# A change to a kernel

A Trainium2 kernel in Tile. Each change is traced through the code before it is run; then its result is given, and at the end why.

## The inputs

From the reference program:

~~~python
D_MODEL = 2048
BATCH = 1
SEQ = 256
DEPTH = 2
GRID_W = 64
N_MIXERS = 2
HEAD_DIM = 128
A_HEADS = 16
A_KV_HEADS = 4
ROPE_THETA = 10000.0
A_Q_BLOCK = 128
A_QKV_WIDTH = (A_HEADS + 2 * A_KV_HEADS) * HEAD_DIM
B_GROUPS = ((128, 1), (512, 4), (2048, 16))
B_HEADS_PER_GROUP = 8
B_Q_BLOCK = 64
B_WIDTH = len(B_GROUPS) * B_HEADS_PER_GROUP * HEAD_DIM
B_QKV_WIDTH = 3 * B_WIDTH
REL_BUCKETS = 32
REL_MAX_DISTANCE = 1024
D_FF = 5632
CONV_WIDTH = 3
EPS = 1e-6
NEG_INF = -1e30
N_A_LAYERS = (DEPTH + 1) // 2
N_B_LAYERS = DEPTH // 2
kernel_name = "hybrid_axial_gqa_dilated_convffn_encoder"
_drawn_inputs = setup_inputs
def setup_inputs(seed: int = 0) -> dict:
    key = jax.random.key(seed)
    ks = jax.random.split(key, 16)
    f32 = jnp.float32
    nrm = lambda k, shape, sc: jax.random.normal(k, shape, f32) * sc
    return {
        "x": jax.random.normal(ks[0], (BATCH, SEQ, D_MODEL), f32),
        "a_w_qkv": nrm(ks[1], (N_A_LAYERS, D_MODEL, A_QKV_WIDTH), D_MODEL ** -0.5),
        "a_w_o": nrm(ks[2], (N_A_LAYERS, A_HEADS * HEAD_DIM, D_MODEL), (A_HEADS * HEAD_DIM) ** -0.5),
        "a_q_gain": 1.0 + nrm(ks[3], (N_A_LAYERS, HEAD_DIM), 0.02),
        "a_k_gain": 1.0 + nrm(ks[4], (N_A_LAYERS, HEAD_DIM), 0.02),
        "b_w_qkv": nrm(ks[5], (N_B_LAYERS, D_MODEL, B_QKV_WIDTH), D_MODEL ** -0.5),
        "b_w_o": nrm(ks[6], (N_B_LAYERS, B_WIDTH, D_MODEL), B_WIDTH ** -0.5),
        "rel_bias": nrm(ks[7], (REL_BUCKETS, len(B_GROUPS) * B_HEADS_PER_GROUP), 0.5),
        "mix_norm": 1.0 + nrm(ks[8], (DEPTH, D_MODEL), 0.02),
        "ffn_norm": 1.0 + nrm(ks[9], (DEPTH, D_MODEL), 0.02),
        "w_up": nrm(ks[10], (DEPTH, D_MODEL, 2 * D_FF), D_MODEL ** -0.5),
        "conv_w": nrm(ks[11], (DEPTH, CONV_WIDTH, 2 * D_FF), CONV_WIDTH ** -0.5),
        "conv_b": nrm(ks[12], (DEPTH, 2 * D_FF), 0.01),
        "w_down": nrm(ks[13], (DEPTH, D_FF, D_MODEL), D_FF ** -0.5),
        "final_norm": 1.0 + nrm(ks[14], (D_MODEL,), 0.02),
    }
def setup_inputs(seed=0):
    import zlib
    import numpy as np
    out = dict(_drawn_inputs(seed))
    spreads = {}
    factors = {'a_q_gain': 8.0,
     'a_k_gain': 8.0,
     'mix_norm': 8.0,
     'conv_b': 5.507,
     'final_norm': 21.625,
     'ffn_norm': 4.929,
     'rel_bias': 3.565}
    for name, (base, spread) in spreads.items():
        noise = np.random.default_rng([zlib.crc32(name.encode()), seed]).standard_normal(out[name].shape)
        drawn = base * np.exp(spread * noise) if base else spread * noise
        out[name] = __import__('jax').numpy.asarray(drawn.astype(out[name].dtype))
    for name, factor in factors.items():
        out[name] = (out[name] * factor).astype(out[name].dtype)
    return out
~~~

## The kernel

This version passes the check below. Parts that the changes do not touch are left out, as marked.

~~~python
from contextlib import ExitStack
from functools import partial
import concourse.bass as bass
import concourse.tile as tile
from concourse import mybir
from concourse._compat import with_exitstack
F32 = mybir.dt.float32
F32R = mybir.dt.float32r
AF = mybir.ActivationFunctionType
ALU = mybir.AluOpType
AX = mybir.AxisListType
P = 128
D = 2048
NT = 256
NKT = D // P
EPS = 1e-6
NPAIR = 11
NROW = 32 * NPAIR
HALVES = ((0, 6), (6, 11))
SCALE = 128.0 ** -0.5
NRAW, NHL = 4, 4
AHEAD = 60
UP = 2, 4, 6, 8
MIX = (0, 1), (0, 2), (1, 1), (1, 2)
MIX_ORDER = (1, 0), (2, 0), (3, 0), (1, 1), (2, 1), (0, None), (3, 1)
EVEN = range(0, 16, 2)
UP_ORDER = (1, 0), (2, 0), (3, 0), (0, None), (1, 1), (2, 1), (3, 1)
NWARM = 11
QC = [(q, c) for q in range(4) for c in range(4)]
BY_POOL, BY_ACT, BY_DVE = QC[:7], QC[7:13], QC[13:]
@with_exitstack
def tile_encoder(ctx: ExitStack, tc: tile.TileContext, x, xT, w_a, w_ao, q_gain, k_gain, w_b, w_bo,
                 rel_bias, gains, w_up, conv, w_down, final_norm, rope, ident_c, onehot, out):
    nc = tc.nc
    PS = bass.MemoryType.PSUM
    cpool = ctx.enter_context(tc.tile_pool(name="cpool", bufs=1))
    hpool = ctx.enter_context(tc.tile_pool(name="hpool", bufs=1))
    spool = ctx.enter_context(tc.tile_pool(name="spool", bufs=1))
    small = ctx.enter_context(tc.tile_pool(name="small", bufs=2))
    accp = ctx.enter_context(tc.tile_pool(name="accp", bufs=4, space=PS))
    psp = ctx.enter_context(tc.tile_pool(name="psp", bufs=4, space=PS))
    dpool = ctx.enter_context(tc.tile_pool(name="dpool", bufs=1, space=bass.MemoryType.DRAM))
    ident = cpool.tile([P, P], F32, name="ident")
    gain = cpool.tile([P, 4, NKT], F32, name="gain")
    nhalf = cpool.tile([P, 8], F32, name="nhalf")
    act0 = cpool.tile([P, 8], F32, name="act0")
    nc.gpsimd.memset(nhalf, -0.5)
    nc.scalar.dma_start(gain, gains)
    nc.scalar.activation(act0, nhalf, AF.Copy)
    nc.gpsimd.dma_start(ident, ident_c)
    h = hpool.tile([P, 2, D], F32, name="h")
    small.tile([P, 8], F32, name="space", bufs=1)
    uid = [0]
    def nm(s):
        uid[0] += 1
        return f"{s}_{uid[0]}"
    def ps_tile():
        return psp.tile([P, 512], F32, tag="ps", name=nm("ps"))
    turn = [0]
    def copy(o, i):
        turn[0] ^= 1
        if turn[0]:
            nc.scalar.activation(o, i, AF.Copy)
        else:
            nc.vector.tensor_copy(o, i)
    pending, spare, beside = [], [], []
    def start(gen):
        if next(gen, StopIteration) is not StopIteration:
            pending.append(gen)
    def step(mid=False):
        if mid:
            beside[:] = [g for g in beside if next(g, StopIteration) is not StopIteration]
            return
        while pending:
            if next(pending[0], StopIteration) is not StopIteration:
                return
            pending.pop(0)
        if spare and next(spare[0], StopIteration) is StopIteration:
            spare.pop(0)
    def drain(keep=0):
        while len(pending) > keep or beside:
            step(True)
            if len(pending) > keep:
                step()
    extra, count = [None], [0]
    def raw_tile():
        count[0] += 1
        if extra[0] and count[0] % 3 == 0:
            pool, tags = extra[0]
            tags.append(tags.pop(0))
            return pool.tile([P, 2, 512], F32, tag=tags[0], name=nm("raw"), bufs=2 if len(tags) == 1 else 1)
        return spool.tile([P, 2, 512], F32, tag="raw", name=nm("raw"), bufs=NRAW)
    newest, evac = [None], [None]
    def of_m(x, m):
        return x[m] if isinstance(x, tuple) else x[:, m * P:(m + 1) * P]
    def feed(accs, lhs, kg, wap, first, last, by_m=False, pieces=1, mid=None, begun=()):
        raws, w = [], 2048 // pieces
        for i in range(max(pieces, 2)):
            if pieces < 4 or i % 2 == 0:
                raws.append(raw_tile())
            w = min(w, 1024)
            r = raws[-1].rearrange("p a c -> p (a c)")
            k = i % 2 if pieces == 4 else 0
# ... lines 104 to 106 left out
        def mms(order):
            for m, kt in order:
                (wh, wl), j = hls[kt // 2], kt % 2
                xh, xl = lhs[4 * kg + kt][:2]
                st, sp = first and kt == 0 and m not in begun, last and kt == 3
                xh, xl = of_m(xh, m), of_m(xl, m)
                nc.tensor.matmul(accs[m], xh, wh[:, j, :], start=st, stop=False)
                nc.tensor.matmul(accs[m], xh, wl[:, j, :], start=False, stop=False)
                nc.tensor.matmul(accs[m], xl, wh[:, j, :], start=False, stop=sp)
        hls = []
        for s in range(2):
            wh = spool.tile([P, 2, 512], F32R, tag="wh", name=nm("wh"), bufs=NHL)
            wl = spool.tile([P, 2, 512], F32R, tag="wl", name=nm("wl"), bufs=NHL)
# ... lines 120 to 132 left out
    def new_acc():
        return [accp.tile([P, 512], F32, tag="acc", name=nm("acc")) for _ in range(2)]
    def project(w, n, lhs, kgs, by_m=False):
        accs = new_acc()
        for i, kg in enumerate(kgs):
            end = i == len(kgs) - 1
            feed(accs, lhs, kg, w[n, kg], i == 0, end, by_m and end)
        return accs
    def fast_unit(acc, pick, wap0, wap1, begun, end, spot):
        def load(wap, i):
            r = raw_tile()
            nc.sync.dma_start(r.rearrange("p a c -> p (a c)"), wap[:, i * 1024:(i + 1) * 1024])
            return r
# ... lines 146 to 148 left out
        for i, (q, r) in enumerate(((1, b11), (2, b21), (3, b22), (5, t1), (7, b12), (6, t2), (4, t4))):
            wh = spool.tile([P, 2, 512], F32R, tag="wh", name=nm("wh"), bufs=NHL)
            wl = spool.tile([P, 2, 512], F32R, tag="wl", name=nm("wl"), bufs=NHL)
# ... lines 152 to 157 left out
            for j in range(2):
                st = q not in begun and j == 0
                sp = q in end and j == 1
                a, b = (x[j] if isinstance(x, tuple) else x[:, j] for x in (xh, xl))
                nc.tensor.matmul(acc[q], a, wh[:, j], start=st, stop=False)
                nc.tensor.matmul(acc[q], a, wl[:, j], start=False, stop=False)
                nc.tensor.matmul(acc[q], b, wh[:, j], start=False, stop=sp)
            begun.add(q)
            if spot is not None:
                step(i % 2 == 0)
    def fold(acc, n0, n1, one, two):
        def hs(m, n):
            return h[:, m, n * 512:(n + 1) * 512]
# ... lines 171 to 185 left out
    def pair(wd, ns, lhs, order, spot, folds, post, hurry=0, ready=None):
        (a2, a4), (a3, a8) = new_acc(), new_acc()
        acc, begun = {2: a2, 3: a3, 4: a4, 8: a8}, set()
        sides = [a2, a4], [a3, a8]
        fasts = [kg for kg, side in order if side is None]
        added = []
        def finish(side):
            add_residual(sides[side], ns[side])
            added.append(side)
        def closing():
            yield from fold(acc, *ns, *folds())
            for side in range(2 if post else 0):
                yield
                while side not in added:
                    yield
                post(ns[side])
        for i, (kg, side) in enumerate(order):
            while ready is not None and kg not in ready:
                step()
            if side is None:
                if kg == fasts[0]:
                    while beside:
                        step(True)
                    while ready is not None and "u" not in ready:
                        step()
                    acc.update({q: ps_tile() for q in (1, 5, 6, 7)})
                later = {s for _, s in order[i + 1:]}
                end = [q for q, s in ((1, None), (5, None), (6, None), (7, None), (2, 0), (4, 0), (3, 1))
                       if not later & {None, s}]
                fast_unit(acc, lhs[-1 - kg], wd[ns[0], kg], wd[ns[1], kg], begun, end, spot)
                if kg == fasts[-1]:
                    beside.append(closing())
                    if 0 not in later:
                        finish(0)
                continue
            mine = ((2, 4), (3, 8))[side]
            end = not any(s in (side, None) for _, s in order[i + 1:])
            feed(sides[side], lhs, kg, wd[ns[side], kg], not begun.issuperset(mine), end,
                 begun=[m for m in range(2) if mine[m] in begun])
            begun.update(mine)
# ... lines 226 to 230 left out
    def project_last(w, n, lhs, kgs, first_done, last_done):
# ... lines 232 to 235 left out
        for kg in kgs[-2:]:
            hls = []
            for i in range(2):
                raw = raw_tile()
                wh, wl = (spool.tile([P, 2, 512], F32R, tag=t, name=nm(t), bufs=NHL) for t in ("wh", "wl"))
# ... lines 241 to 246 left out
        def mms(o, m, cols, kg, hls, first, last):
            for kt in range(4):
                (wh, wl), j = hls[kt // 2], kt % 2
                xh, xl = lhs[4 * kg + kt][:2]
                xh, xl = of_m(xh, m), of_m(xl, m)
                nc.tensor.matmul(o, xh, wh[:, j, cols], start=first and kt == 0, stop=False)
                nc.tensor.matmul(o, xh, wl[:, j, cols], start=False, stop=False)
                nc.tensor.matmul(o, xl, wh[:, j, cols], start=False, stop=last and kt == 3)
# ... lines 255 to 282 left out
    def split_in_order(hi, lo, src):
        tc.keep_in_program_order(nc.scalar.activation(hi, src, AF.Copy))
        tc.keep_in_program_order(nc.vector.tensor_tensor(lo, src, hi.bitcast(F32), ALU.subtract))
    def split(hi, lo, src):
        if lo is None:
            copy(hi, src)
            return
        nc.scalar.activation(hi, src, AF.Copy)
        nc.vector.tensor_tensor(lo, src, hi.bitcast(F32), ALU.subtract)
    def split_scaled(hi, lo, src, sc):
        nc.scalar.activation(hi, src, AF.Copy, scale=sc)
        if lo is None:
            return
        nc.vector.scalar_tensor_tensor(lo, src, sc, hi.bitcast(F32), ALU.mult, ALU.subtract)
    def mm3(o, lhsT, rhs, ls, rs, start, stop):
        (lh, ll), (rh, rl) = lhsT, rhs
        if ll is None:
            nc.tensor.matmul(o, lh[ls], rh[rs], start=start, stop=stop)
            return
        nc.tensor.matmul(o, lh[ls], rh[rs], start=start, stop=False)
        nc.tensor.matmul(o, lh[ls], rl[rs], start=False, stop=False)
        nc.tensor.matmul(o, ll[ls], rh[rs], start=False, stop=stop)
    def pair_tile(pool, shape, tag, bufs=1, whole=False):
        if whole:
            return pool.tile(shape, F32, tag=tag + "h", name=nm(tag), bufs=bufs), None
        return tuple(pool.tile(shape, F32R, tag=tag + c, name=nm(tag + c), bufs=bufs) for c in "hl")
    def new_hT(kt):
        t = hpool.tile([P, 2 * NT], F32R, tag=f"x{kt}", name=nm("xh"))
        return t[:, :NT], t[:, NT:], t
    def pair_slot(kt, shape, dt=F32, name="pr"):
        return hpool.tile(shape, dt, tag=f"a{kt // 2}", name=nm(name))
    def new_slots(kts):
        slots = {}
        for kt in kts[::2]:
            t = slots["t", kt] = pair_slot(kt, [P, 4, NT], F32R, "a")
            for j in range(2):
                slots[kt + j] = t[:, 2 * j], t[:, 2 * j + 1]
        return slots
    def sumsq_cols(ss, n, junk):
        for m in range(2):
            nc.scalar.activation(junk(), h[:, m, n * 512:(n + 1) * 512], AF.Square,
                                 accum_out=ss[:, m, n:n + 1])
    def quad_tile(pool, tag, bufs=1):
        return pool.tile([P, 4, 8, 32], F32, tag=tag, name=nm("quad"), bufs=bufs)
    def wide_tile(pool, tag, bufs=1):
        return pool.tile([P, 8, P], F32, tag=tag, name=nm("wide"), bufs=bufs)
    def quad_T(quad, at, src):
        nc.vector.transpose(quad[:, :, at, :], src.rearrange("p (x c t) -> p c x t", c=4, t=32))
    def quad_move(o, quad, qcs=QC):
        for q, c in qcs:
            nc.gpsimd.tensor_copy(o[32 * c:32 * c + 32, :, 32 * q:32 * q + 32],
                                  quad[32 * q:32 * q + 32, c])
    def block_T(o, s, b, g):
        rows, cols = slice(32 * g, 32 * g + 32), slice(32 * b, 32 * b + 32)
        nc.vector.transpose(o[cols].rearrange("p a (m t) -> p a m t", m=2)[:, :, :, rows],
                            s[rows].rearrange("p m (a c) -> p a m c", c=P)[:, :, :, cols])
    next_space = [None]
    def quad_place(o, quad, which, pool):
        for i in which:
            q, c = QC[i]
            dst, src = o[32 * c:32 * c + 32, :, 32 * q:32 * q + 32], quad[32 * q:32 * q + 32, c]
            if i in pool:
                nc.gpsimd.tensor_copy(dst, src)
            else:
                nc.scalar.activation(dst, src, AF.Copy)
    def late_transpose(hT, n, g, pool, tag, new_quad):
        def put(kt, src):
            hT[kt] = new_hT(kt)
            split_scaled(*hT[kt][:2], src, gain[:, g, kt:kt + 1])
# ... lines 352 to 384 left out
    def rsqrt_mean(dst, ss, n, eps=EPS):
        w = ss.shape[-1]
        ms = small.tile([P, w], F32, tag="ms", name=nm("ms"))
        nc.vector.tensor_scalar(ms, ss, 1.0 / n, eps, op0=ALU.mult, op1=ALU.add)
        nc.gpsimd.tensor_tensor(dst, ms, nhalf[:, :w], ALU.pow)
    warm = spool.tile([P, 2, 512], F32R, tag="wl", name="warm", bufs=NHL)
    nc.vector.memset(warm[:, 0, :].bitcast(F32), 0.0)
    wps = ps_tile()
    for _ in range(NWARM):
        nc.tensor.matmul(wps, warm[:, 0, :P], warm[:, 0, :], start=True, stop=True)
    def finish_rstd(ss):
        tot = small.tile([P, 2], F32, tag="tot", name=nm("tot"))
        nc.vector.tensor_reduce(tot, ss, axis=AX.X, op=ALU.add)
        rstd = small.tile([P, 2], F32, tag="rstd", name=nm("rstd"))
        rsqrt_mean(rstd, tot, D)
        return rstd
    def add_residual(accs, n):
        for m in range(2):
            hs = h[:, m, n * 512:(n + 1) * 512]
            nc.vector.tensor_tensor(hs, accs[m], hs, ALU.add)
    def new_ss():
        return small.tile([P, 2, 4], F32, tag="ss", name=nm("ss"))
    def junk_of(pool):
        return lambda: pool.tile([P, 512], F32, tag="junk", name=nm("junk"))
    def load_taps(l):
        cr = spool.tile([P, 3, P], F32, tag="cr", name=nm("cr"), bufs=1)
        cw = spool.tile([P, NROW], F32, tag="cw", name=nm("cw"), bufs=1)
        rows = conv[l].rearrange("b o (r c) -> (b o r) c", c=P)
        nc.gpsimd.dma_start(cr[:, 0:2, :], rows[0:2 * P].rearrange("(a p) c -> p a c", p=P))
        nc.gpsimd.dma_start(cr[:NROW - 2 * P, 2, :], rows[2 * P:NROW])
        def turn():
            yield
            t = ps_tile()
            for a in range(3):
                w = min(P, NROW - a * P)
                nc.tensor.transpose(t[:, a * P:a * P + w], cr[:w, a, :], ident[:w, :w])
            nc.vector.tensor_copy(cw, t[:, :NROW])
        return cw, turn()
    def evac_scaled(pool, accs, rstd, bufs=2):
        o = pool.tile([P, 2, 512], F32, tag="stg", name=nm("stg"), bufs=bufs)
        for m in range(2):
            evac[0] = nc.scalar.activation(o[:, m, :], accs[m], AF.Copy, scale=rstd[:, m:m + 1])
        return o
    def sums_begun(lhs, kg, r, st, wait=0):
        for _ in range(wait):
# ... lines 430 to 443 left out
    def sums_made(lhs, kg, at, st, picks):
        own = [pair_slot(at + 2 * i, [P, 4, 2, P], F32R, "s") for i in range(2)]
        split_in_order(*own, st.rearrange("p i (j t) -> p i j t", j=2))
        pick = {q: tuple(tuple(lhs[4 * kg + b + j][i][:, m * P:(m + 1) * P] for j in range(2)) for i in range(2))
                for q, b, m in ((1, 0, 0), (2, 2, 0), (4, 2, 1))}
        for q, i in ((5, 0), (6, 1), (7, 2), (3, 3)):
            pick[q] = own[0][:, i], own[1][:, i]
        picks[kg] = pick
    def sums(lhs, kg, at, r, st, picks):
        yield from sums_begun(lhs, kg, r, st)
        sums_made(lhs, kg, at, st, picks)
    def up_pair(w, ns, lhs, order, picks, junk, fold_tile, first_done):
        (a2, a4), (a3, a8) = new_acc(), new_acc()
        acc, begun = {2: a2, 3: a3, 4: a4, 8: a8}, set()
        sides = (a2, a4), (a3, a8)
        tt = nc.vector.tensor_tensor
        for i, (kg, side) in enumerate(order):
            later = {s for _, s in order[i + 1:]}
            if side is None:
                acc.update({q: ps_tile() for q in (1, 5, 6, 7)})
                end = [q for q, s in ((1, None), (5, None), (6, None), (7, None), (2, 0), (4, 0), (3, 1))
                       if not later & {None, s}]
                fast_unit(acc, picks[kg], w[ns[0], kg], w[ns[1], kg], begun, end, None)
            else:
                mine = ((2, 4), (3, 8))[side]
                feed(sides[side], lhs, kg, w[ns[side], kg], not begun.issuperset(mine),
                     not later & {side, None}, begun=[m for m in range(2) if mine[m] in begun])
                begun.update(mine)
            if 0 in begun or not begun >= {1, 2} or later & {0, None}:
                continue
            begun.add(0)
            a, t = junk(), fold_tile()
            v, w_ = t[:, 0], t[:, 1]
# ... lines 477 to 488 left out
    def ffn(l, hT, ss_in, cw, g_next, last, side=None):
        with tc.tile_pool(name=nm("fpool"), bufs=1) as fp:
            junk = junk_of(fp)
            next_space[0] = fp, ("quad", 2), ("cv", 1)
            quad_tile(fp, "quad", 2)
            wide_tile(fp, "cv")
            fp.tile([P, 6, 2, P], F32R, tag="sx", name=nm("sx"), bufs=2)
            drain(1)
            step()
            rstd = finish_rstd(ss_in)
            part = small.tile([P, 2], F32, tag="part", name=nm("part"), bufs=1)
            hTn, ss = {}, new_ss()
            fins = []
            def fin(c0, c1):
                return fins[c0 // 512][:, c0 % 512:(c1 - 1) % 512 + 1]
            def load_fin():
                for n in range(4):
                    fins.append(hpool.tile([P, 512], F32, tag=f"x{n}", name=nm("fin")))
                    nc.gpsimd.dma_start(fins[n], final_norm[n * 512:(n + 1) * 512].partition_broadcast(P))
            def tap(n, j, i):
                k = 16 * n + 4 * (0, 2, 1, 3)[i] + j
                return cw[:, k:k + 1]
            def u_tile(i):
                return fp.tile([P, 4 * 2 * 129], F32, tag=f"u{i}", name=nm("u"))
            us = []
            def spot(i):
                return u_tile(i)[:, :1024].rearrange("p (a c) -> p a c", a=2)
            def folds():
                return [fp.tile([P, 2, 512], F32, tag=t, name=nm("fold")) for t in ("stg", "st")]
            def st_tile():
                return fp.tile([P, 2, 512], F32, tag="st", name=nm("fold"))
            def new_us():
                us[:] = [u_tile(i).rearrange("p (j m t) -> p j m t", j=4, m=2) for i in range(3)]
                for u in us:
                    nc.gpsimd.memset(u[:, :, 0, P:], 0.0)
            def halves(v):
                return v.rearrange("p (m t) -> p m t", m=2)
            def conv(blk):
                n, u, c = blk
                for j in range(4):
                    tc.keep_in_program_order(nc.scalar.activation(
                        halves(c[:, j]), u[:, j, :, :P], AF.Identity, bias=tap(n, j, 3), scale=tap(n, j, 1)))
                    if j == 1:
                        yield
                flat = u.rearrange("p j m t -> p j (m t)")
                for j in range(4):
                    cj = halves(c[:, j])
                    for i, o in ((0, 0), (2, 1)):
                        nc.vector.scalar_tensor_tensor(cj, halves(flat[:, j, o:o + NT])[:, ::-1], tap(n, j, i), cj,
                                                       ALU.mult, ALU.add)
                    if j == 1:
                        yield
            def turned(s, u, at_once=False):
                quad = quad_tile(fp, "quad", 2)
                for m in range(2):
                    quad_T(quad, slice(m, 8, 2), s[:, m])
                def move(i, put):
                    q, c = QC[i]
                    put(u[32 * c:32 * c + 32, :, :, 32 * q:32 * q + 32],
                        quad[32 * q:32 * q + 32, c].rearrange("p (j m) t -> p j m t", m=2))
                for i in range(0, 16, 2):
                    move(i, nc.gpsimd.tensor_copy)
                if not at_once:
                    yield
                for i in range(1, 16, 2):
                    move(i, partial(nc.scalar.activation, func=AF.Copy))
            def gate_gen(accs, blk, value):
                s = evac_scaled(fp, accs, rstd, 1)
                yield
                yield from turned(s, blk[1])
                if value is not None:
                    for _ in range(1 if blk[0] not in UP else 4 if value[5] // 4 - 1 in fast else 3):
                        yield
                    with tc.issue_after(evac[0].ins):
                        nc.scalar.activation(value[3], value[3], AF.Silu)
                    yield from product(value)
            def product(value):
                n, u, cv, cg, _, _ = value
                yield from conv((n, u, cv))
                nc.vector.tensor_tensor(cv, cg, cv, ALU.mult)
            def value_gen(accs, blk, gate, last):
                s = evac_scaled(fp, accs, rstd, 1)
                yield
                if gate[0] + 1 in (p for _, p in HALVES):
                    yield from turned(s, blk[1], True)
                    yield
                    yield from conv(gate)
                    nc.scalar.activation(gate[2], gate[2], AF.Silu)
                    yield
                    yield from act_split(last)
                    return
                yield from turned(s, blk[1])
                wait = 5 if last is None or gate[0] + 1 in UP else 4 if gate[0] in UP else 2
                if gate[0] + 1 in UP and last is not None and last[5] // 4 in fast:
                    for _ in range(wait):
                        yield
                    wait = 1
                if last is not None:
                    for _ in act_split(last):
                        yield
                        wait -= 1
                    wait -= 1
                for _ in range(max(wait, 1)):
                    yield
                yield from conv(gate)
            def act_split(value):
                slots, k0 = value[4:]
                cv = value[2]
                if k0 // 4 in fast:
                    slots[-1 - k0 // 4], *parts = combined(cv, k0)
                    if hf == 1:
                        plain_too(k0, 20 + 2 * fast.index(k0 // 4), *parts)
                    ready.add(k0 // 4)
                    yield
                    return
                slots.update(new_slots(range(k0, k0 + 4)))
                for j in range(4):
                    hi, lo = slots[k0 + j]
                    tc.keep_in_program_order(nc.scalar.activation(hi, cv[:, j, :], AF.Copy))
                    nc.vector.tensor_tensor(lo, cv[:, j, :], hi.bitcast(F32), ALU.subtract)
                    if j == 1:
                        yield
                ready.add(k0 // 4)
            def combined(cv, k0):
                v = cv.rearrange("p (b j) (m t) -> p b j m t", b=2, m=2)
                st = fp.tile([P, 4, 2, P], F32, tag="quad", name=nm("st"), bufs=2)
                a11, a21, a12, a22 = v[:, 0, :, 0], v[:, 0, :, 1], v[:, 1, :, 0], v[:, 1, :, 1]
# ... lines 616 to 618 left out
                sx = fp.tile([P, 6, 2, P], F32R, tag="sx", name=nm("sx"), bufs=2)
# ... lines 620 to 627 left out
            def plain_too(k0, spot, v, sx):
                c = pair_slot(spot, [P, 2, 2, P], F32R, "c")
                split_in_order(c[:, 0], c[:, 1], v[:, 0, :, 1])
                for kt in range(4):
                    b, j = divmod(kt, 2)
                    one = (sx[:, 4, j], sx[:, 5, j]) if b else (c[:, 0, j], c[:, 1, j])
                    slots[k0 + kt] = (sx[:, b, j], one[0]), (sx[:, 2 + b, j], one[1])
            def flush(value):
                yield
                yield from product(value)
                ready.add("u")
                yield
                yield
                yield from act_split(value)
            def next_u():
                us.append(us.pop(0))
                return us[0]
# ... lines 645 to 647 left out
            for hf, (p0, p1) in enumerate(HALVES):
# ... lines 649 to 653 left out
                for p in range(p0, p1):
                    k0 = 4 * (p - p0)
                    cg = fp.tile([P, 4, NT], F32, tag="cg", name=nm("cg"))
                    cv = fp.tile([P, 4, NT], F32, tag="cv", name=nm("cv"))
                    gate, value = (p, next_u(), cg), (NPAIR + p, next_u(), cv, cg, slots, k0)
                    def gate_done(accs, gate=gate, last_value=last_value):
                        gen = gate_gen(accs, gate, last_value)
                        if gate[0] in UP:
                            next(gen)
                            beside.append(gen)
                        else:
                            start(gen)
                    first = partial(sums, hT, 0, 16, cg, cv, picks)
                    if p == p0 and hf == 1:
                        sums_made(hT, 0, 16, early[1], picks)
                    if p == 0:
# ... lines 670 to 672 left out
                    else:
                        gate_done(project(w_up[l], p, hT, kgs))
                        va = project(w_up[l], NPAIR + p, hT, kgs)
                    extra[0] = fp, ["raw2"]
                    start(value_gen(va, value, gate, last_value))
                    last_value = value
                    if p == 1 and side is not None:
                        spare.append(side())
                start(flush(last_value))
                def post(n):
                    if hf == 1 and last:
                        for m in range(2):
                            hs = h[:, m, n * 512:(n + 1) * 512]
                            nc.scalar.activation(junk(), hs, AF.Square, accum_out=ss[:, m, n:n + 1])
                            nc.gpsimd.tensor_tensor(hs, hs, fin(n * 512, (n + 1) * 512), ALU.mult)
                        if n == 2:
                            nc.vector.tensor_reduce(part, ss[:, :, :3], axis=AX.X, op=ALU.add)
                            nc.vector.tensor_scalar(part, part, 1.0 / D, EPS, op0=ALU.mult, op1=ALU.add)
                    elif hf == 1:
                        sumsq_cols(ss, n, junk)
                        start(late_transpose(hTn, n, g_next, fp, "cg", lambda: quad_tile(fp, "quad", 2)))
                def done(accs, n):
                    add_residual(accs, n)
                    post(n)
                def square_into(hs, sc):
                    nc.vector.scalar_tensor_tensor(junk()[:, :hs.shape[-1]], hs, 1.0, hs, ALU.mult, ALU.mult,
                                                   accum_out=sc)
                def root(sc, base):
                    ms = small.tile([P, 1], F32, tag="ms", name=nm("ms"))
                    nc.vector.tensor_scalar(ms, sc, 1.0 / D, base, op0=ALU.mult, op1=ALU.add)
                    r = small.tile([P, 1], F32, tag="rstd", name=nm("rstd"))
                    nc.gpsimd.tensor_tensor(r, ms, nhalf[:, :1], ALU.pow)
                    return r
                outv = out.rearrange("(p m) c -> m p c", m=2)
                def put(m, c0, c1, how, r):
                    hs = h[:, m, c0:c1]
                    if how == "fin":
                        nc.vector.scalar_tensor_tensor(hs, hs, r, fin(c0, c1), ALU.mult, ALU.mult)
                    elif how == "act":
                        nc.scalar.activation(hs, hs, AF.Copy, scale=r)
                    else:
                        nc.vector.tensor_scalar(hs, hs, r, None, op0=ALU.mult)
                def send(m, c0, c1, eng):
                    eng.dma_start(outv[m, :, c0:c1], h[:, m, c0:c1])
                def first_out(acc):
                    hs = h[:, 0, 1536:]
                    nc.vector.tensor_tensor(hs, acc, hs, ALU.add)
                    square_into(hs, ss[:, 0, 3:4])
                    r = root(ss[:, 0, 3:4], part[:, 0:1])
                    put(0, 1536, 2048, "fin", r)
                    put(0, 0, 1024, "act", r)
                    put(0, 1024, 1536, "act", r)
                    send(0, 0, 1024, nc.sync)
                    send(0, 1024, 2048, nc.sync)
                def last_out(acc, parts):
                    hs = h[:, 1, 1536:]
                    nc.vector.tensor_tensor(hs, acc, hs, ALU.add)
                    s2 = small.tile([P, 2], F32, tag="s2", name=nm("s2"), bufs=1)
# ... lines 731 to 733 left out
                    base = small.tile([P, 1], F32, tag="base", name=nm("base"), bufs=1)
# ... lines 735 to 754 left out
                if hf == 0:
                    for ns in (0, 1), (2, 3):
                        if ns[0] == 2:
                            early = [fp.tile([P, 4, NT], F32, tag=t, name=nm(t)) for t in ("cg", "cv")]
# ... lines 759 to 784 left out
        return hTn, ss
    def out_proj(w, slots, kgs, late, g_next, junk, pool, tag, new_quad, cuts=(), units=None):
        hTn, ss = {}, new_ss()
        def post(n):
            sumsq_cols(ss, n, junk)
            start(late_transpose(hTn, n, g_next, pool, tag, new_quad))
        def done(accs, n):
            add_residual(accs, n)
            post(n)
# ... lines 794 to 809 left out
    def recombined(kg, slots, own, tmp):
# ... lines 811 to 829 left out
        slots[-1 - kg] = pick
    def evac_split(pool, accs, rstd, whole=None):
        hi, lo = pair_tile(pool, [P, 2, 512], "v") if whole is None else (whole, None)
        for m in range(2):
            split_scaled(hi[:, m, :], lo if lo is None else lo[:, m, :], accs[m], rstd[:, m:m + 1])
        return hi, lo
# ... lines 836 to 848 left out
    def heads_T_dve(o, s, pool, tag):
        hi, lo = o
        t = hi if lo is None else pool.tile([P, 4, NT], F32, tag=tag, name=nm("tT"))
        for b in range(4):
            if b:
                yield
            for g in range(4):
                block_T(t, s, b, g)
        if lo is not None:
            split(hi, lo, t)
    def mixer_a():
        with tc.tile_pool(name="apool", bufs=1) as ap:
# ... lines 861 to 863 left out
            rp = ap.tile([P, 2, 2, P], F32, tag="pTh", name="rp", bufs=4)
            gbs = ap.tile([P, 4, P], F32, tag="pTl", name="gbs", bufs=4)
            tabs = {}
            rstd = []
            def tables():
                nc.sync.dma_start(rp, rope)
                for i, (nme, g) in enumerate((("k", k_gain), ("q", q_gain))):
                    gb = gbs[:, i, :]
                    nc.sync.dma_start(gb, g.partition_broadcast(P))
                    ct = ap.tile([P, 2, P], F32, name="ct_" + nme)
                    st = ap.tile([P, 2, P], F32, name="st_" + nme)
# ... lines 875 to 882 left out
            def load_xT(n):
                xt = ap.tile([P, 4, NT], F32, tag=("qTh", "qTl", "vh", "vl")[n], name=nm("xt"))
                def load(j0, j1):
                    nc.sync.dma_start(xt[:, j0:j1, :], xT[:, 4 * n + j0:4 * n + j1, :])
                def prep(j):
                    kt = 4 * n + j
                    hT[kt] = new_hT(kt)
                    split_scaled(*hT[kt][:2], xt[:, j, :], gain[:, 0, kt:kt + 1])
# ... lines 891 to 896 left out
                def mid(i):
                    if i < 3:
                        load(i + 1, i + 2)
                    prep(i)
                return mid
            def load_x(n):
                nc.sync.dma_start(h[:, :, n * 512:(n + 1) * 512],
                                  x[:, n * 512:(n + 1) * 512].rearrange("(p m) c -> p m c", m=2))
                sumsq_cols(ss_in, n, junk)
# ... lines 906 to 919 left out
            def qk_post(accs, which, keep, scale=1.0, spread=False):
                s = evac_scaled(ap, accs, rstd[0], 1)
                ct, st = tabs[which]
                ssq = small.tile([P, 8], F32, tag="ssq", name=nm("ssq"))
                r = small.tile([P, 8], F32, tag="rqk", name=nm("rqk"), bufs=3)
                ro = ap.tile([P, 2, 512], F32, tag="ro", name=nm("ro"))
                t2 = ap.tile([P, 2, 512], F32, tag="t2", name=nm("t2"))
# ... lines 927 to 952 left out
            def k_gen(accs):
                keep = []
                yield from qk_post(accs, "k", keep)
                ro, rk = keep
                yield
                for m in range(2):
                    kv = ro[:, m, :].rearrange("p (a c) -> p a c", a=4)
                    nc.vector.tensor_tensor(kv, kv, rk[:, 4 * m:4 * m + 4, None].to_broadcast([P, 4, P]),
                                            ALU.mult)
                yield
                yield from heads_T_dve(kT, ro, ap, "t2")
# ... lines 964 to 967 left out
            def attend(g, accs):
                keep = []
                yield from qk_post(accs, "q", keep, SCALE, g > 0)
                ro, rq = keep
                rqv = rq.rearrange("p (m a) -> p m a", m=2)
                qT = pair_tile(ap, [P, 4, NT], "qT")
                yield
                beside.append(weigh(g, ro, rq, rqv, qT))
            def weigh(g, ro, rq, rqv, qT):
# ... lines 977 to 979 left out
                for i in range(4):
# ... lines 981 to 985 left out
                    mx = small.tile([P, 2], F32, tag="mx", name=nm("mx"), bufs=3)
# ... lines 987 to 992 left out
                    l = small.tile([P, 2], F32, tag="l", name=nm("l"), bufs=3)
# ... lines 994 to 1023 left out
            def new_pT():
                return pair_tile(ap, [P, 4, P], "pT", 4)
            def turn_pair(i, prs):
                quad = pair_slot(16 + i, [P, 4, 8, 32], name="quad")
                for j in range(2):
                    yield
                    quad_T(quad, slice(4 * j, 4 * j + 4), prs[j].rearrange("p m c -> p (m c)"))
                return quad
            def by_transfer(g, i, prs):
                quad = yield from turn_pair(i, prs)
                there = dpool.tile([P, 4, 256], F32, tag="there", name=nm("there"), bufs=3)
# ... lines 1035 to 1046 left out
                def pTs():
                    for j in range(2):
                        pT = new_pT()
                        split_in_order(*(t.rearrange("p x (q t) -> p q x t", q=4) for t in pT),
                                       o[:, :, 4 * j:4 * j + 4, :])
                        yield pT
                yield from times_v(g, i, pTs())
            def by_copies(g, i, prs):
                quad = yield from turn_pair(i, prs)
                o = pair_slot(20 + i, [P, 8, P], name="wide")
                quad_move(o, quad)
                for _ in range(3):
                    yield
                def pTs():
                    for j in range(2):
                        pT = new_pT()
                        split_in_order(*pT, o[:, 4 * j:4 * j + 4])
                        yield pT
                yield from times_v(g, i, pTs())
            def by_identity(g, i, prs):
                def pTs():
                    for j in range(2):
                        t = ps_tile().rearrange("p (x c) -> p x c", c=P)
                        for m in range(2):
                            for kt in range(2):
                                nc.tensor.transpose(t[:, 2 * m + kt, :], prs[j][:, m, kt * P:(kt + 1) * P], ident)
                        pT = new_pT()
                        split(*pT, t)
                        yield pT
# ... lines 1076 to 1082 left out
    scr = dpool.tile([24, 1024], F32, name="scr")
    def bias_lines():
        oc, oh, ln = (pair_slot(kt, [P, 1024], dt, t) for kt, t, dt in ((22, "oc", F32), (20, "oh", F32R), (14, "ln", F32)))
        nc.gpsimd.dma_start(oc, onehot)
        rb = small.tile([P, 24], F32, name="rb", bufs=1)
# ... lines 1088 to 1091 left out
        rh, rl = (small.tile([P, 24], F32R, name=t, bufs=1) for t in ("rh", "rl"))
# ... lines 1093 to 1103 left out
    def mixer_b(hT, ss_in):
        with tc.tile_pool(name="bpool", bufs=1) as bp:
# ... lines 1106 to 1112 left out
            btg = bp.tile([P, 2, 4, P], F32, tag="btg", name="btg")
            def lines(first, start, n=4):
                return bass.AP(tensor=scr.tensor, offset=scr.offset + first * 1024 + start - (P - 1),
                               ap=[[1, P], [1024, n], [1, P]])
            def biases(hf, g):
                if g == 0:
                    bt0 = [bp.tile([P, 2, 2, NT], F32, tag=f"e{n}", name=nm("bt0")) for n in range(2)]
# ... lines 1120 to 1131 left out
            def tmp():
                return bp.tile([P, 4, NT], F32, tag="pT", name=nm("tmp"), bufs=2)
            def fold_tile():
                return bp.tile([P, 2, 512], F32, tag="vh", name=nm("fold"))
            cw, turn = load_taps(1)
            allp = slice(None)
            for hf in range(2):
                nmx = small.tile([P, 3, 8], F32, tag="nmx", name=nm("nmx"))
                lsum = small.tile([P, 3, 8], F32, tag="lsum", name=nm("lsum"))
                nmv = nmx.rearrange("p g (m a) -> p g m a", m=2)
                probs = []
                e = small.tile([P, 3, 8], F32, tag="e", name=nm("e"))
                def heads(o, s):
                    hi, lo = o
                    t = hi if lo is None else bp.tile([P, 4, NT], F32, tag="vl", name=nm("tT"))
# ... lines 1147 to 1158 left out
                def k_gen(accs, kT):
                    ks = evac_scaled(bp, accs, rstd)
                    yield
                    yield from heads(kT, ks)
                def s_gen(g, accs, kT, bts, nmx=nmx, lsum=lsum, nmv=nmv, probs=probs, e=e):
# ... lines 1164 to 1169 left out
                    W = NT if g == 0 else P
                    for i in range(4):
# ... lines 1172 to 1177 left out
                        lg = bp.tile([P, 2, NT], F32, tag="lg", name=nm("lg"), bufs=2)
# ... lines 1179 to 1199 left out
                    mn = small.tile([P, 8], F32, tag="mn", name=nm("mn"))
# ... lines 1201 to 1210 left out
                def value_stage(hf=hf, probs=probs, e=e, vs=vs):
# ... lines 1212 to 1226 left out
                    def place(quad, n):
                        o = wide_tile(bp, ("kTh", "kTl", "qTh", "qTl")[n])
                        if hf == 1 and n > 1:
                            quad_place(o, quad, range(16), EVEN)
                        else:
                            quad_move(o, quad)
                        if n < 2:
                            for i in range(2):
                                turned[0, 2 * n + i] = o[:, 4 * i:4 * i + 4].rearrange("p x c -> p (x c)")
                        else:
                            for i in range(4):
                                turned[n - 1, i] = o[:, 2 * i:2 * i + 2].rearrange("p x c -> p (x c)")
                    def new_quad():
                        return quad_tile(bp, "stg", 2)
                    def round_head(i):
                        both = bp.tile([P, 2, 2 * NT], F32R, tag="pT", name=nm("pT"), bufs=2)
                        pTs[i] = hi, lo = both[:, 0], both[:, 1]
                        src = turned.pop((0, i))
                        tc.keep_in_program_order(nc.scalar.activation(hi, src, AF.Copy))
                        nc.vector.tensor_tensor(lo, src, hi.bitcast(F32), ALU.subtract)
# ... lines 1247 to 1298 left out
                        def k_done(accs, g=g, kTs=kTs):
                            kTs.append(pair_tile(bp, [P, 4, NT], "kT", 1, g > 0))
                            gen = k_gen(accs, kTs[0])
                            next(gen)
                            beside.append(gen)
# ... lines 1304 to 1316 left out
                v12 = [bp.tile([P, 2, 512], F32, tag=f"e{n}", name=nm("v12")) for n in range(2)]
# ... lines 1318 to 1322 left out
            def own(kg):
                return pair_tile(bp, [P, 4, NT], "qT" if kg else "kT")
            def spot(i):
                t = ("vh", 1) if i == 0 else ("pT", 2)
                return bp.tile([P, 2, 512], F32, tag=t[0], name=nm("sum"), bufs=t[1])
            def folds():
                return [bp.tile([P, 2, 512], F32, tag=t, name=nm("fold")) for t in ("btg", "vh")]
# ... lines 1330 to 1335 left out
def _bucket(rel):
    import numpy as np
    nb, exact = 16, 8
    n = np.abs(rel)
    nf = np.maximum(n, 1).astype(np.float32)
    big = exact + (np.log(nf / np.float32(exact)) / np.float32(np.log(1024 / exact))
                   * np.float32(nb - exact)).astype(np.int32)
    big = np.minimum(big, nb - 1)
    return np.where(rel > 0, nb, 0) + np.where(n < exact, n, big)
# ... lines 1345 to 1364 left out
    return rope, np.eye(P, dtype=np.float32), oh
def _pack(w):
    k, n = w.shape
    return w.reshape(k // 512, 4, P, n // 512, 512).transpose(3, 0, 2, 1, 4).reshape(n // 512, k // 512, P, 2048)
def kernel(**inputs):
# ... lines 1370 to 1377 left out
    conv = np.concatenate([a["conv_w"], a["conv_b"][:, None, :]], axis=1)
    conv = conv[:, [0, 2, 1, 3]].reshape(2, 4, 2 * NPAIR, 512).transpose(0, 2, 1, 3).reshape(2, 2 * NPAIR, 1, 2048)
# ... lines 1380 to 1400 left out
    for name, v in ins:
        v = np.ascontiguousarray(v)
        arrays[f"in_{name}_dram"] = v
        args.append(nc.dram_tensor(f"in_{name}_dram", v.shape, mybir.dt.from_np(v.dtype), kind="ExternalInput").ap())
    args.append(nc.dram_tensor("out_0_dram", (NT, D), F32, kind="ExternalOutput").ap())
# ... lines 1406 to 1410 left out
~~~

## The check

Each version is built for the chip and then run in the instruction-level simulator with its race detector on. The run must end, and the outputs must be finite and agree with the reference within bounds. A version can fail by a data race, a semaphore race, a deadlock, NaN or inf, wrong values, a read of memory that it has not written, or a refusal by the build. The simulator fills memory that was never written with NaN and refuses most reads of bytes that still belong to an earlier tile. Tile gives a tile its slot at its first write; tiles of one tag take their slots in the order in which the code first writes them, while other ready work may be reordered; a deadlock over slots is found when the kernel is built. The race detector takes semaphore waits and drains, with what follows from them, as order. Queue order serves between TensorE's matmuls and transposes, except in the row-tile case below; on another engine it does not order a compute instruction's write after an earlier compute instruction's read, whatever the distance. It also counts as data races, when nothing orders them, two engines on one PSUM bank and 32-partition quadrant, reads included; two matmuls from different row tiles of one tiling mode into one bank and quadrant; and two Pool instructions in which different Q7 cores both read or both write the same 16 partitions, the cores being counted from each operand's start partition. A wait on an engine's compute instruction covers its earlier compute instructions. Most reads of SBUF or PSUM bytes last written under another tensor's name are refused, padding included.

## Change 1, to the kernel above

~~~diff
--- before.py
+++ after.py
@@ -85,10 +85,10 @@
     extra, count = [None], [0]
     def raw_tile():
         count[0] += 1
-        if extra[0] and count[0] % 3 == 0:
+        if extra[0] and count[0] % (3 if len(extra[0][1]) > 1 else 5) == 0:
             pool, tags = extra[0]
             tags.append(tags.pop(0))
-            return pool.tile([P, 2, 512], F32, tag=tags[0], name=nm("raw"), bufs=2 if len(tags) == 1 else 1)
+            return pool.tile([P, 2, 512], F32, tag=tags[0], name=nm("raw"))
         return spool.tile([P, 2, 512], F32, tag="raw", name=nm("raw"), bufs=NRAW)
     newest, evac = [None], [None]
     def of_m(x, m):
@@ -538,6 +538,29 @@
                                                        ALU.mult, ALU.add)
                     if j == 1:
                         yield
+            def flat_of(u):
+                return u.rearrange("p j m t -> p j (m t)")
+            def conv_begun(blk):
+                n, u, c = blk
+                t = fp.tile([P, 4, NT], F32, tag="side", name=nm("side"))
+                flat = flat_of(u)
+                for j in range(4):
+                    tc.keep_in_program_order(nc.scalar.activation(
+                        halves(c[:, j]), u[:, j, :, :P], AF.Identity, bias=tap(n, j, 3), scale=tap(n, j, 1)))
+                    nc.gpsimd.tensor_scalar(halves(t[:, j]), halves(flat[:, j, :NT])[:, ::-1], tap(n, j, 0), None,
+                                            op0=ALU.mult)
+                    if j == 1:
+                        yield
+                nc.gpsimd.dma_start(c.rearrange("p j t -> p (j t)"), t.rearrange("p j t -> p (j t)"),
+                                    accum_op=ALU.add)
+                yield
+                for j in range(4):
+                    nc.gpsimd.tensor_scalar(flat[:, j, 1:NT + 1], flat[:, j, 1:NT + 1], tap(n, j, 2), None, op0=ALU.mult)
+            def conv_ended(blk):
+                n, u, c = blk
+                side = flat_of(u)[:, :, 1:NT + 1].rearrange("p j (m t) -> p j m t", m=2)[:, :, ::-1]
+                cv = c.rearrange("p j (m t) -> p j m t", m=2)
+                nc.vector.tensor_tensor(cv, cv, side, ALU.add)
             def turned(s, u, at_once=False):
                 quad = quad_tile(fp, "quad", 2)
                 for m in range(2):
@@ -561,12 +584,18 @@
                         yield
                     with tc.issue_after(evac[0].ins):
                         nc.scalar.activation(value[3], value[3], AF.Silu)
-                    yield from product(value)
-            def product(value):
+                    yield from product(value, True)
+                if blk[0] + 1 not in (p for _, p in HALVES):
+                    yield from conv_begun(blk)
+            def product(value, begun=False):
                 n, u, cv, cg, _, _ = value
-                yield from conv((n, u, cv))
+                if begun:
+                    conv_ended((n, u, cv))
+                else:
+                    yield from conv((n, u, cv))
                 nc.vector.tensor_tensor(cv, cg, cv, ALU.mult)
             def value_gen(accs, blk, gate, last):
+                blk = blk[:3]
                 s = evac_scaled(fp, accs, rstd, 1)
                 yield
                 if gate[0] + 1 in (p for _, p in HALVES):
@@ -590,7 +619,8 @@
                     wait -= 1
                 for _ in range(max(wait, 1)):
                     yield
-                yield from conv(gate)
+                conv_ended(gate)
+                yield from conv_begun(blk)
             def act_split(value):
                 slots, k0 = value[4:]
                 cv = value[2]
~~~

### Trace

1. The hunks, in order.
- Hunk 1: `raw_tile` takes an extra tile every 5th call when one tag is listed (every 3rd otherwise), and drops `bufs=`, so tag "raw2" in `fp` (a `bufs=1` pool) goes from 2 slots to 1.
- Hunk 2: new `flat_of`, `conv_begun`, `conv_ended`. New tag "side" in `fp`, [128, 4, 256] F32. Tap 0 moves to Pool plus an accumulating SBUF to SBUF DMA into `c`. Tap 2 becomes an in-place Pool multiply on `u`, then one Vector add.
- Hunk 3: `gate_gen` calls `product(value, True)` and then `conv_begun(blk)` except for the last gate of a half; `product` gains `begun`.
- Hunk 4: `value_gen`, whose `blk` is cut to (n, u, cv) at the end of hunk 3, ends with `conv_ended(gate)` and `conv_begun(blk)` in place of `conv(gate)`.

2. Space. A "raw2" slot is 2·512·4 = 4096 bytes per partition and one is freed. "side" is 4·256·4 = 4096 bytes. `fp` keeps its size. With two or more tags the old code already gave `bufs=1`. The single slot is read by split instructions in `feed` and `fast_unit`, whose lines are left out.

3. Does begun plus ended equal `conv`? `u` is [128, 4, 2, 129], so a `flat` row has 258 elements: m0 tokens at 0..127, a zero at 128, m1 tokens at 129..256, element 257 unused. `new_us` zeroes only `u[:, :, 0, P:]`, which is index 128.
- Tap 0, old: `halves(flat[:, j, 0:NT])[:, ::-1] * tap0 + cj`. New: the same product into `t`, then added by DMA. The terms match.
- Tap 2, old: `halves(flat[:, j, 1:NT+1])[:, ::-1] * tap2 + cj`. New: indices 1..256 are scaled in place, then read with m reversed. The terms match again.
- The in-place multiply reads only written bytes: `turned` writes 0..127 and 129..256. Index 128 becomes 0·tap, still zero, so the pad serves the next block. Index 257 is not read. Index 0 stays unscaled and `conv_ended` does not read it.
- The activation and the tap 0 multiply of all four j are traced before the in-place loop, and Tile tracks the write after those reads.

4. The accumulating DMA. The Trainium skill, "DMA: Bandwidth & Descriptors", allows accumulation only on the GpSimd queue and warns that other accesses to the destination must wait for it. It is issued by `nc.gpsimd`, both sides are F32, 128 partitions by 1024 contiguous elements, each named once. The activations on `c` come before it and `conv_ended` after it, both through Tile's waits. Legal and ordered.

5. The new Pool instructions. Operands are SBUF, all start at partition 0 and span 128 partitions, and so does the pointer scalar from `cw`. Each Q7 core keeps its own 16 partitions, so the four multiplies do not cross cores among themselves. Among their neighbours are the moves of `turned`, taken in step 9.

6. Pairing of begun and ended, with HALVES (0,6), (6,11).
- Gates 0..4 and 6..9: begun in `gate_gen`, ended in `value_gen` of the same p, then Silu in `gate_gen(p+1)`.
- Gates 5 and 10: `blk[0] + 1` is 6 or 11, so not begun; the early branch of `value_gen` runs the whole `conv(gate)` and returns.
- Values 0..4 and 6..9: begun at the end of `value_gen`, ended by `product(value, True)` in `gate_gen(p+1)`.
- Values 5 and 10: not begun; `flush` calls `product(value)` with the whole `conv`.
- `last_value` at p0 = 6 is set in lines left out, unchanged. Each block is convolved once, provided the trace order holds.

7. Rotation of three `u` tiles. `us` = [u0,u1,u2]; gate 0 gets u1, value 0 u2, gate 1 u0, value 1 u1, gate 2 u2, value 2 u0. Gate p+1 reuses the tile of value p−1, ended in `gate_gen(p)`. Value p+1 reuses the tile of gate p, ended in `value_gen(p)`. The last reads stay in the generators that held them before.

8. Does the trace order hold when generators interleave? For p outside UP = (2,4,6,8), `start(gen)` puts the gate in `pending`, and `step()` runs only `pending[0]` until it ends, so gate p and value p are traced in sequence. For p in UP the gate goes to `beside`, advanced by `step(True)`, while `value_gen(p−1)` may still be in `pending`.
- Old `value_gen(p−1)`: after the wait, `conv(gate)` has 2 yields and ends on the third step. The Silu on `value[3]` in the beside gate needed it finished.
- New: `conv_ended(gate)` comes at the first step, earlier than needed. `conv_begun(blk)` has 2 yields (`j == 1`, and after the DMA) and ends on the third step. The length is the same.
- `product(value, True)` follows the Silu with no yield between, so it needs `conv_begun` finished at the point where the old code needed `conv(gate)` finished: the same step count. Closed by the equal yield counts.
- Gate p in UP: old tail after the Silu is `product`, 2 yields. New tail is `product` with none and `conv_begun` with 2. It ends on the same mid step. `conv_ended(gate)` in `value_gen(p)` sits where `conv(gate)` began: after 1 + 1 yields and at least 4 more for `gate[0] in UP`.
- Was the old gate generator finished by then? The old code needed only `turned` of gate p there, but also the product of value p−1 before `act_split(last)`, which precedes the conv point and reads `cv`. So the old tail had ended before `act_split`, and the new tail ends at the same step, before `conv_ended(gate)`.
- First gate of a half, `value` None: the generator grows by 2 yields. For p = 6, in UP and beside, the waits are skipped, so it ends after 4 mid steps, sooner than gates 2, 4, 8. The mid steps are in `feed`, partly left out. For p = 0 the launch is in lines 670 to 672, left out; in `pending` it only delays the queue by 2 steps.

9. Slots. `cg` and `cv` have one slot each. `cg(p)` is now first written in `gate_gen(p)`, after `tensor_tensor(cv, cg, cv)` of p−1, the last read of `cg(p−1)`. `cv(p)` is first written at the end of `value_gen(p)`, after `act_split(last)`, the last read of `cv(p−1)`. In each case the release is traced ahead of the first write. For p = 0, `first = partial(sums, hT, 0, 16, cg, cv, picks)` uses `cg`, `cv` as scratch, possibly, before `gate_done`; `sums_begun` is left out, and the activation rewrites all of `c` afterwards. At p = 6 `sums_made` reads `early[1]` (tag "cv") in the loop head, and `early[0]` is read in `sums_begun`, earlier than `cg(6)`. "side": each tile is written, read by its DMA, and released. Two `conv_begun` overlapping in trace would threaten a cycle; step 8 has the value one end before the Silu and the gate one end before `act_split`.
- Pool neighbours: moves in `turned` write `u` at partition 32c from `quad` at 32q, so cores differ from the multiplies. Move then multiply on the same `u` is a read after write, and multiply then the next block's move a write after write; both are dependencies that Tile guards. Different `u` tiles share no bytes, but the rule on different Q7 cores asks only for the same 16 partitions.

10. Weighing. No fault certain on every schedule was found. Possible ones: a misordered trace for gate 6 or gate 0 through unseen step counts, a slot cycle on the single "raw2", and a builder refusal of the four-dimensional reversed operand in `conv_ended`. The riskiest new access is `conv_ended` reading `u` scaled in place by another generator; the two yields of `conv_begun`, equal to those of `conv`, close it. The forecast is a pass.

Verdict before the run: it passes the check (chance of passing: 62 in 100).

### Result

The version passed the check. It also gave the right result on a Trainium2 chip.

## Why change 1 passed

A near version read memory that it had not written, or went out of bounds:

~~~text
RuntimeError: Attempt to read data for sbuf tensor u_547_2636 (id: 489) accessed memory that's potentially conflicting with
  - qTl_366_1728 (line 308, id: 333)
~~~

From that version to this one:

~~~diff
--- before.py
+++ after.py
@@ -556,5 +556,5 @@
                 yield
                 for j in range(4):
-                    nc.gpsimd.tensor_scalar(u[:, j], u[:, j], tap(n, j, 2), None, op0=ALU.mult)
+                    nc.gpsimd.tensor_scalar(flat[:, j, 1:NT + 1], flat[:, j, 1:NT + 1], tap(n, j, 2), None, op0=ALU.mult)
             def conv_ended(blk):
                 n, u, c = blk
~~~

The easiest place to break was the in-place tap 2 multiply on `u`. A row of `u` holds 2·129 = 258 elements. `turned` writes flat indices 0..127 and 129..256. `nc.gpsimd.memset(u[:, :, 0, P:], 0.0)` writes 128. No printed line writes 257.

The rule comes from the check's description: most reads of SBUF or PSUM bytes last written under another tensor's name are refused, padding included.

The passing line works on `flat[:, j, 1:NT + 1]`, indices 1..256. All of these are written, and they are exactly what `conv_ended` reads. The near version read `u[:, j]`, indices 0..257, and that line is the only difference. Its message reports a read of `u_547_2636` conflicting with `qTl_366_1728`, likely the `qT` pair from the closed `apool`. The message names no element, but 257 is the only unwritten index in that range. The old `conv` reads 0..127 and 129..256 in its activation, and 0..255 and 1..256 in its taps, so it never touched 257.

The other risk was trace order between generators. `conv_begun` yields twice, as `conv` did, so the tail of `value_gen` keeps its length, and so does that of `gate_gen` when `value` is set and the gate is not the last of a half. Gates 5 and 10 skip `conv_begun`, so their tails lose two yields. The near version on a chip: not run.

The trace in hindsight. Step 3 decided it: it laid out the 258-element row and found "Index 257 is not read". Step 10 ranked generator order as riskiest, although the near version broke on 257.

Step 8 is false in "at least 4 more for `gate[0] in UP`". With `last` set, `wait` = 4, `act_split` yields once, `wait` falls to 2, and 2 yields follow. The count is 3. Its argument through `act_split` still holds. Step 5 is false in "the four multiplies": `conv_begun` issues eight on Pool, four for each of the two taps, all from partition 0. Step 9 places the first write of `cg(p)` in `gate_gen(p)` and of `cv(p)` in `value_gen(p)`; for p = 5 and 10, by step 6, the whole `conv` writes them in `value_gen` and `flush`.

Steps 2, 6, 8 and 9 rested on left-out lines (`feed`, `fast_unit`, `last_value`, `sums_begun`). The pass settles the single "raw2" slot, the order for gates 0 and 6, and the reversed operand in `conv_ended`.

To carry over. When a change adds an in-place operation on a tile with padded rows, list which indices are written under that tile's name and check that the slice covers only those. A whole-row view also reads the unwritten padding element.
